# Pairing of the next layer's modulation-weight chunks inside the feed-forward weight stream, and spreading the next layer's parameter loads over feed-forward blocks

A Trainium2 kernel in raw Bass, reviewed for correctness before it was run.

## The reference

~~~python
import jax, jax.numpy as jnp
from jax import lax
import numpy as np
D_MODEL = 2048
BATCH = 1
SEQ = 128
DEPTH = 2
DEC_BATCH = 1
DEC_SEQ = 128
PAST_LEN = 128
GRID_W = 64
D_MIX = D_MODEL
HEAD_DIM = 128
N_HEADS = (D_MIX // 2) // HEAD_DIM
N_KV_HEADS = 2
GROUP = N_HEADS // N_KV_HEADS
D_ATTN = N_HEADS * HEAD_DIM
D_KV = N_KV_HEADS * HEAD_DIM
ROPE_THETA = 10000.0
Q_BLOCK = 128
D_CONV = D_MIX // 4
CONV_WIDTH = 3
D_RWKV = D_MIX // 4
RWKV_HEAD = 64
RWKV_HEADS = D_RWKV // RWKV_HEAD
DECAY_RANK = 32
A_RANK = 32
GATE_RANK = 96
D_RWKV_IN = 3 * D_RWKV + DECAY_RANK + A_RANK + GATE_RANK
D_IN = D_ATTN + 2 * D_KV + 3 * D_CONV + D_RWKV_IN
SPLIT_IN = [D_ATTN, D_ATTN + D_KV, D_ATTN + 2 * D_KV, D_ATTN + 2 * D_KV + D_CONV,
            D_ATTN + 2 * D_KV + 2 * D_CONV, D_ATTN + 2 * D_KV + 3 * D_CONV]
SPLIT_RWKV = [D_RWKV, 2 * D_RWKV, 3 * D_RWKV, 3 * D_RWKV + DECAY_RANK,
              3 * D_RWKV + DECAY_RANK + A_RANK]
D_FF = -(-(8 * D_MODEL) // (3 * 256)) * 256
N_MOD = 6
EPS = 1e-6
GN_EPS = 64e-5
kernel_name = 'hybrid_dit_parallel_heads_step'
def rmsnorm(x, g):
    xf = x.astype(jnp.float32)
    y = xf * lax.rsqrt(jnp.mean(xf * xf, axis=-1, keepdims=True) + EPS)
    return (y * g.astype(jnp.float32)).astype(x.dtype)
def axial_rope(n):
    rows = n // GRID_W
    row = jnp.repeat(jnp.arange(rows), GRID_W).astype(jnp.float32)
    col = jnp.tile(jnp.arange(GRID_W), rows).astype(jnp.float32)
    half = HEAD_DIM // 2
    inv = 1.0 / (ROPE_THETA ** (jnp.arange(0, half, 2, dtype=jnp.float32) / half))
    ar = row[:, None] * inv
    ac = col[:, None] * inv
    ang = jnp.concatenate([ar, ar, ac, ac], axis=-1)
    return jnp.cos(ang), jnp.sin(ang)
def apply_rope(x, cos, sin):
    x1, x2, x3, x4 = jnp.split(x, 4, axis=-1)
    rot = jnp.concatenate([-x2, x1, -x4, x3], axis=-1)
    cos = cos[None, :, None, :].astype(x.dtype)
    sin = sin[None, :, None, :].astype(x.dtype)
    return x * cos + rot * sin
def shift_prev(u):
    return jnp.pad(u, ((0, 0), (1, 0), (0, 0)))[:, :-1]
def shift_next(u):
    return jnp.pad(u, ((0, 0), (0, 1), (0, 0)))[:, 1:]
def short_conv(u, w):
    return shift_prev(u) * w[0] + u * w[1] + shift_next(u) * w[2]
def attention(q, k, v):
    b, n = q.shape[:2]
    nb = n // Q_BLOCK
    qb = q.reshape(b, nb, Q_BLOCK, N_KV_HEADS, GROUP, HEAD_DIM).swapaxes(0, 1)
    scale = HEAD_DIM ** -0.5
    def block(qi):
        s = jnp.einsum('bqkgd,bskd->bkgqs', qi, k).astype(jnp.float32) * scale
        p = jax.nn.softmax(s, axis=-1).astype(v.dtype)
        return jnp.einsum('bkgqs,bskd->bqkgd', p, v)
    o = lax.map(block, qb)
    return o.swapaxes(0, 1).reshape(b, n, D_ATTN)
def rwkv_scan(r, w, k, v, kk, a, s0, reverse):
    xs = tuple(t.swapaxes(0, 1) for t in (r, w, k, v, kk, a))
    def step(S, inp):
        r_t, w_t, k_t, v_t, kk_t, a_t = inp
        sa = jnp.einsum('bhij,bhj->bhi', S, -kk_t)
        S = (S * w_t[:, :, None, :] + sa[..., None] * (kk_t * a_t)[:, :, None, :]
             + v_t[..., None] * k_t[:, :, None, :])
        return S, jnp.einsum('bhij,bhj->bhi', S, r_t)
    S, y = lax.scan(step, s0, xs, reverse=reverse)
    return y.swapaxes(0, 1), S
def rwkv_mixer(u, s0, P, l):
    dt = u.dtype
    b, n = u.shape[:2]
    u = u + P['rwkv_mu'][l] * (0.5 * (shift_prev(u) + shift_next(u)) - u)
    u = u.astype(jnp.float32)
    r, k, v, xw, xa, xg = jnp.split(u, SPLIT_RWKV, axis=-1)
    def hs(t):
        return t.reshape(b, n, RWKV_HEADS, RWKV_HEAD)
    def f(name):
        return P[name][l].astype(jnp.float32)
    g = jax.nn.sigmoid(xg) @ f('rwkv_g_up')
    kk = hs(k * f('rwkv_k_k'))
    kk = kk * lax.rsqrt(jnp.sum(kk * kk, axis=-1, keepdims=True) + 1e-12)
    rh, vh = hs(r), hs(v)
    r_k = f('rwkv_r_k')
    s0 = s0.astype(jnp.float32)
    ys, bonuses, states = [], [], []
    for d in range(2):
        w = -jax.nn.softplus(-(f('rwkv_w0')[d] + jnp.tanh(xw) @ f('rwkv_w_up')[d])) - 0.5
        decay = jnp.exp(-jnp.exp(w))
        a = jax.nn.sigmoid(f('rwkv_a0')[d] + xa @ f('rwkv_a_up')[d])
        kd = hs(k * (1.0 + (a - 1.0) * f('rwkv_k_a')))
        yd, Sd = rwkv_scan(rh, hs(decay), kd, vh, kk, hs(a), s0[:, d], reverse=(d == 1))
        ys.append(yd)
        bonuses.append(jnp.sum(rh * kd * r_k, axis=-1, keepdims=True) * vh)
        states.append(Sd)
    y = ys[0] + ys[1]
    mean = jnp.mean(y, axis=-1, keepdims=True)
    var = jnp.mean(jnp.square(y - mean), axis=-1, keepdims=True)
    yn = ((y - mean) * lax.rsqrt(var + GN_EPS)).reshape(b, n, D_RWKV) * f('rwkv_ln_g') + f('rwkv_ln_b')
    out = (yn + (bonuses[0] + bonuses[1]).reshape(b, n, D_RWKV)) * g
    return out.astype(dt), jnp.stack(states, axis=1)
def layer(x, mod, P, l, rope, ctx_k, ctx_v, s0):
    b, n = x.shape[:2]
    sh_a, sc_a, g_a, sh_f, sc_f, g_f = jnp.split(mod, N_MOD, axis=-1)
    ng = P['norm_g'][l]
    h = rmsnorm(x, ng[0]) * (1 + sc_a) + sh_a
    proj = h @ P['w_in'][l]
    q, k, v, cb, cc, ch, ur = jnp.split(proj, SPLIT_IN, axis=-1)
    q = rmsnorm(q.reshape(b, n, N_HEADS, HEAD_DIM), P['q_norm'][l])
    k = rmsnorm(k.reshape(b, n, N_KV_HEADS, HEAD_DIM), P['k_norm'][l])
    v = v.reshape(b, n, N_KV_HEADS, HEAD_DIM)
    if rope is None:
        keys, vals = k, v
    else:
        q = apply_rope(q, rope[0], rope[1])
        k = apply_rope(k, rope[0], rope[1])
        keys = jnp.concatenate([k, ctx_k], axis=1)
        vals = jnp.concatenate([v, ctx_v], axis=1)
    attn = attention(q.reshape(b, n, N_KV_HEADS, GROUP, HEAD_DIM), keys, vals)
    conv = cb * short_conv(cc * ch, P['conv_w'][l])
    rw, S = rwkv_mixer(ur, s0, P, l)
    o = jnp.concatenate([attn, conv, rw], axis=-1) @ P['w_out'][l]
    x = x + g_a * rmsnorm(o, ng[1])
    h = rmsnorm(x, ng[2]) * (1 + sc_f) + sh_f
    ff = (jax.nn.silu(h @ P['w_gate'][l]) * (h @ P['w_up'][l])) @ P['w_down'][l]
    x = x + g_f * rmsnorm(ff, ng[3])
    return x, k, v, S
def setup_inputs(seed: int = 0) -> dict:
    key = jax.random.key(seed)
    ks = jax.random.split(key, 32)
    def nrm(i, shape, scale):
        return jax.random.normal(ks[i], shape, jnp.float32) * scale
    L, D = DEPTH, D_MODEL
    return {
        'x_prompt': nrm(0, (BATCH, SEQ, D), 1.0),
        'x_sample': nrm(1, (DEC_BATCH, DEC_SEQ, D), 1.0),
        'cache_k': nrm(2, (DEC_BATCH, L, PAST_LEN, N_KV_HEADS, HEAD_DIM), 1.0),
        'cache_v': nrm(3, (DEC_BATCH, L, PAST_LEN, N_KV_HEADS, HEAD_DIM), 1.0),
        'state_rwkv': nrm(4, (DEC_BATCH, L, 2, RWKV_HEADS, RWKV_HEAD, RWKV_HEAD), 0.1),
        'c': nrm(5, (DEC_BATCH, D), 1.0),
        'c_ctx': nrm(6, (D,), 1.0),
        'w_ada': nrm(7, (L, D, N_MOD * D), D ** -0.5),
        'b_ada': nrm(8, (L, N_MOD * D), 0.01),
        'norm_g': 1.0 + nrm(9, (L, 4, D), 0.05),
        'w_in': nrm(10, (L, D, D_IN), D ** -0.5),
        'q_norm': 1.0 + nrm(11, (L, HEAD_DIM), 0.05),
        'k_norm': 1.0 + nrm(12, (L, HEAD_DIM), 0.05),
        'conv_w': nrm(13, (L, CONV_WIDTH, D_CONV), CONV_WIDTH ** -0.5),
        'rwkv_mu': 0.5 + nrm(14, (L, D_RWKV_IN), 0.1),
        'rwkv_w0': nrm(15, (L, 2, D_RWKV), 1.0),
        'rwkv_w_up': nrm(16, (L, 2, DECAY_RANK, D_RWKV), 0.1),
        'rwkv_a0': nrm(17, (L, 2, D_RWKV), 0.1),
        'rwkv_a_up': nrm(18, (L, 2, A_RANK, D_RWKV), 0.1),
        'rwkv_g_up': nrm(19, (L, GATE_RANK, D_RWKV), GATE_RANK ** -0.5),
        'rwkv_k_k': 0.85 + nrm(20, (L, D_RWKV), 0.02),
        'rwkv_k_a': 1.0 + nrm(21, (L, D_RWKV), 0.02),
        'rwkv_r_k': nrm(22, (L, RWKV_HEADS, RWKV_HEAD), 0.1),
        'rwkv_ln_g': 1.0 + nrm(23, (L, D_RWKV), 0.05),
        'rwkv_ln_b': nrm(24, (L, D_RWKV), 0.01),
        'w_out': nrm(25, (L, D_MIX, D), D_MIX ** -0.5),
        'w_gate': nrm(26, (L, D, D_FF), D ** -0.5),
        'w_up': nrm(27, (L, D, D_FF), D ** -0.5),
        'w_down': nrm(28, (L, D_FF, D), D_FF ** -0.5),
    }
def reference(x_prompt, x_sample, cache_k, cache_v, state_rwkv, c, c_ctx, w_ada, b_ada, norm_g,
              w_in, q_norm, k_norm, conv_w, rwkv_mu, rwkv_w0, rwkv_w_up, rwkv_a0, rwkv_a_up,
              rwkv_g_up, rwkv_k_k, rwkv_k_a, rwkv_r_k, rwkv_ln_g, rwkv_ln_b, w_out, w_gate, w_up,
              w_down):
    P = {'norm_g': norm_g, 'w_in': w_in, 'q_norm': q_norm, 'k_norm': k_norm, 'conv_w': conv_w,
         'rwkv_mu': rwkv_mu, 'rwkv_w0': rwkv_w0, 'rwkv_w_up': rwkv_w_up, 'rwkv_a0': rwkv_a0,
         'rwkv_a_up': rwkv_a_up, 'rwkv_g_up': rwkv_g_up, 'rwkv_k_k': rwkv_k_k,
         'rwkv_k_a': rwkv_k_a, 'rwkv_r_k': rwkv_r_k, 'rwkv_ln_g': rwkv_ln_g,
         'rwkv_ln_b': rwkv_ln_b, 'w_out': w_out, 'w_gate': w_gate, 'w_up': w_up,
         'w_down': w_down}
    xp = x_prompt
    s_zero = jnp.zeros((xp.shape[0], 2, RWKV_HEADS, RWKV_HEAD, RWKV_HEAD), jnp.float32)
    ks, vs, ss = [], [], []
    for l in range(DEPTH):
        mod = (jax.nn.silu(c_ctx) @ w_ada[l] + b_ada[l])[None, None, :]
        xp, k_l, v_l, s_l = layer(xp, mod, P, l, None, None, None, s_zero)
        ks.append(k_l)
        vs.append(v_l)
        ss.append(s_l.astype(x_prompt.dtype))
    new_k = jnp.stack(ks, axis=1)
    new_v = jnp.stack(vs, axis=1)
    new_rwkv = jnp.stack(ss, axis=1)
    rope = axial_rope(x_sample.shape[1])
    xs = x_sample
    for l in range(DEPTH):
        mod = (jax.nn.silu(c) @ w_ada[l] + b_ada[l])[:, None, :]
        xs, _, _, _ = layer(xs, mod, P, l, rope, cache_k[:, l], cache_v[:, l], state_rwkv[:, l])
    return (xp, xs, new_k, new_v, new_rwkv)
_drawn_inputs = setup_inputs
def setup_inputs(seed=0):
    import zlib
    import numpy as np
    out = dict(_drawn_inputs(seed))
    spreads = {}
    factors = {'state_rwkv': 8.0, 'q_norm': 8.0, 'rwkv_ln_g': 6.694, 'rwkv_ln_b': 54.455}
    for name, (base, spread) in spreads.items():
        noise = np.random.default_rng([zlib.crc32(name.encode()), seed]).standard_normal(out[name].shape)
        drawn = base * np.exp(spread * noise) if base else spread * noise
        out[name] = __import__('jax').numpy.asarray(drawn.astype(out[name].dtype))
    for name, factor in factors.items():
        out[name] = (out[name] * factor).astype(out[name].dtype)
    return out
~~~

## The kernel before

This version passed the check below.

Parts that the change does not touch are left out, as marked.

~~~python
from contextlib import ExitStack
import numpy as np
import concourse.bass as bass
from concourse import mybir
F32 = mybir.dt.float32
F32R = mybir.dt.float32r
U32 = mybir.dt.uint32
ALU = mybir.AluOpType
ACT = mybir.ActivationFunctionType
AX = mybir.AxisListType.X
P = 128
LAYERS = 2
D = 2048
KT = D // P
NW = 512
HD = 128
NH, NKV = 8, 2
D_QK = (NH + NKV) * HD
D_ATT = D_QK + NKV * HD
D_CONV = 512
D_RW = 512
RW_HEADS, RH = 8, 64
FT = D_RW // P
OFF_CONV = D_ATT
OFF_RW = OFF_CONV + 3 * D_CONV
RANK, GATE_RANK = 32, 96
D_RWIN = 3 * D_RW + 2 * RANK + GATE_RANK
D_IN = OFF_RW + D_RWIN
D_FF = 5632
EPS, GN_EPS, KK_EPS = 1e-6, 64e-5, 1e-12
ALPHA = float(np.exp(-0.5))
SCALE = float(HD) ** -0.5
HALF = P // 2
LEVELS = 6
CPT = KT // 2
LEAD = 4
SLOTS = 2 * LEAD
WIN_TILES = -(-D_IN // NW)
WIN_LAST = D_IN - (WIN_TILES - 1) * NW
OUT_TILES = D // NW
FF_TILES = D_FF // NW
Q_ADA01 = 0
Q_WIN = Q_ADA01 + 8 * 2
Q_ADA2 = Q_WIN + WIN_TILES * 2
Q_WOUT = Q_ADA2 + 16 * 2
Q_FFN = Q_WOUT + OUT_TILES * 2
Q_LAYER = Q_FFN + FF_TILES * 6
ADA_EARLY = 8
FFN_CHUNKS = 3 * CPT
C_ID, C_BO, C_BM, C_LV = 0, 128, 256, 384
C_I2 = C_LV + LEVELS * HALF
C_TRI = C_I2 + HALF
C_COS = C_TRI + 2 * 256
C_SIN = C_COS + P
C_SELT = C_SIN + P
C_ONE = C_SELT + 2
C_HALF = C_ONE + P
C_ALL = C_HALF + 1
COL_MU, COL_W0, COL_A0, COL_KK, COL_KA, COL_RK, COL_LG, COL_LB, COL_CV = 0, 14, 22, 30, 34, 38, 42, 46, 50
ROWS_P = 62
COL_NG = ROWS_P
COL_B = COL_NG + 4 * KT
COLS = COL_B + 6 * KT
VSTEPS, FSTEPS = 68, 27
BARS = 7
S_WOUT = WIN_TILES * 2
S_FFN = S_WOUT + OUT_TILES * 2
S_LAYER = S_FFN + FF_TILES * 6
# ... lines 69 to 97 left out
def hybrid_trunk(nc, A, O):
    ctx = ExitStack()
    with ctx:
        def sb(name, shape, dt=F32, at=ctx):
            return at.enter_context(nc.sbuf_tensor(name, shape, dt))
        def sem(name):
            return ctx.enter_context(nc.semaphore(name))
# ... lines 105 to 128 left out
        bank = [ctx.enter_context(nc.psum_tensor(f"bank{i}", [P, NW], F32)) for i in range(8)]
# ... lines 130 to 147 left out
        with ExitStack() as ph:
            uT = sb("uT", [P, 14, 2, 130], F32, ph)
            with ExitStack() as ph2:
# ... lines 151 to 166 left out
                KR = sb("KR", [P, 2, 2, 2, P], F32, ph2)
                be = sb("be", [P, 2, 2, P], F32, ph2)
                ga = sb("ga", [P, 2, 2, P], F32, ph2)
                AE = sb("AE", [P, 2, 4, 256], F32, ph2)
                BF = sb("BF", [P, 2, 4, 256], F32, ph2)
                AC = sb("AC", [P, 2, 4, HALF], F32, ph2)
                X = sb("X", [P, 2, 4, P], F32, ph2)
# ... lines 174 to 196 left out
        CT = tmp3[:].rearrange("p n g t -> p (n g t)")[:, 0:8 * HALF].rearrange("p (d s t) -> p d s t", d=2, s=4)
        U = ga[:].rearrange("p d g t -> p (d g t)").rearrange("p (d s t) -> p d s t", d=2, s=4)
        Rs = sa_[:, 2:4].rearrange("p d g t -> p (d g) t")
        SA = be[:].rearrange("p d g t -> p (d g) t")
# ... lines 201 to 238 left out
        ff_s, ff_g, ff_u, ff_T, ff_hi, ff_lo, dn_out = (sem(n) for n in (
            "ff_s", "ff_g", "ff_u", "ff_T", "ff_hi", "ff_lo", "dn_out"))
        ENDS = {"pe": end_pe, "act": end_act, "dve": end_dve, "pool": end_pool}
        AB_BANK = (((4, 5), (6, 0)), ((1, 2), (3, 4)))
        halves = ((slice(0, HALF), slice(HALF, P)), (slice(HALF, P), slice(0, HALF)))
        def ffn_base(l, j):
            return l * Q_LAYER + Q_FFN - 2 + 6 * j + (2 * min(j - 1, ADA_EARLY) if l + 1 < LAYERS else 0)
        def ada_in(l, j):
            return l + 1 < LAYERS and 1 <= j <= ADA_EARLY
        def place(l, j, i):
            if i >= FFN_CHUNKS:
                j, i = j + 1, i - FFN_CHUNKS
            return ffn_base(l, j) * 4 + i + (i // 3 if ada_in(l, j) else 0)
        def settle(eng):
            eng.sem_inc(passed, 1)
        def phase_end(eng, who, l, k):
            settle(eng)
            eng.drain().then_inc(ENDS[who], 1)
            for name, s in ENDS.items():
                if name != who:
                    eng.wait_ge(s, l * BARS + k + 1)
            settle(eng)
        class Steps:
            def __init__(self, eng, s, per):
                self.eng, self.s, self.per, self.n = eng, s, per, 0
# ... lines 264 to 275 left out
        def kept(eng, v):
            return v if isinstance(v, int) else eng.snap(v)
        def col1(c):
            return col[:, c:c + 1]
        def dyn(ap, start, size):
            return ap[:, bass.ds(start, size)]
        block = ctx.enter_context(nc.Block())
        @block.sync
        def _(sp):
# ... lines 285 to 288 left out
            sp.dma_start(x[:, 1, :], A["x_sample"][0]).then_inc(x_in, 16)
            def load(q, c, src, width=NW):
                sp.wait_ge(chunk_used, q * 4 + (c + 1))
                sp.dma_start(rawW[:, c % SLOTS, :, 0:width], src).then_inc(raw_full[c % SLOTS], 16)
            def load_tile(q, w, n0, width=NW):
                for c in range(CPT):
                    load(q, c, w[:, 2 * c:2 * c + 2, bass.ds(n0, width)], width)
            def load_down(q, w, j):
                for c in range(2 * OUT_TILES):
                    n0 = (c // 2) * NW
                    load(q, c, w[:, bass.ds(j * 4 + 2 * (c % 2), 2), n0:n0 + NW])
            for l in range(LAYERS):
                wada, win, wout, wgate, wup, wdown = (A[n][l].rearrange("(k p) n -> p k n", p=P) for n in (
# ... lines 302 to 313 left out
                load_tile(ql + Q_FFN, wgate, 0)
                load_tile(ql + Q_FFN + 2, wup, 0)
                if l + 1 < LAYERS:
                    wnext = A["w_ada"][l + 1].rearrange("(k p) n -> p k n", p=P)
                    for j in range(1, FF_TILES):
                        for i in range(FFN_CHUNKS):
                            c = i % CPT
                            if i < 2 * CPT:
                                src = (wgate, wup)[i // CPT][:, 2 * c:2 * c + 2, j * NW:(j + 1) * NW]
                            else:
                                src = wdown[:, (j - 1) * 4 + 2 * (c % 2):(j - 1) * 4 + 2 * (c % 2) + 2, (c // 2) * NW:(c // 2 + 1) * NW]
                            load(0, place(l, j, i), src)
                            if ada_in(l, j) and i % 3 == 2:
                                a = i // 3
                                load(0, place(l, j, i) + 1, wnext[:, 2 * a:2 * a + 2, (j - 1) * NW:j * NW])
                else:
                    with sp.Fori(1, FF_TILES) as j:
                        qb = ql + (Q_FFN - 2) + j * 6
                        load_tile(qb, wgate, j * NW)
                        load_tile(qb + 2, wup, j * NW)
                        load_down(qb + 4, wdown, j - 1)
                load_down(ffn_base(l, FF_TILES - 1) + 6, wdown, FF_TILES - 1)
        @block.scalar
        def _(act):
            def hi(q, c0, c1, width=NW):
                for c in range(c0, c1):
                    act.wait_ge(raw_full[c % SLOTS], q * 8 + 16 * (c // SLOTS + 1))
                    act.wait_ge(chunk_used, q * 4 + (c + 1 + SLOTS - LEAD))
                    act.activation(hiW[:, c % LEAD, :, 0:width], rawW[:, c % SLOTS, :, 0:width],
                                   ACT.Copy).then_inc(hi_ready, 1)
            def tile_done(q):
                act.wait_ge(chunk_used, q * 4 + (CPT + SLOTS))
            def evac(q, out, b, width=NW):
                tile_done(q)
                act.activation(out, bank[b][:, 0:width], ACT.Copy).then_inc(evac_s, 1)
            def squares(xs, src):
                for g in range(2):
                    act.activation(xs[:, g], src[:, g], ACT.Square, accum_out=ss[:, g:g + 1]).then_inc(sq_in, 1)
            def norm(it, tf, sh):
                act.wait_ge(nt_m, it + 1)
# ... lines 354 to 357 left out
                        if kq:
                            act.wait_ge(nt_lo, it * 8 + b)
                        for j in range(4):
                            k = 4 * kq + j
                            e = act.activation(tf[:, 1, j * P:(j + 1) * P], bank[5 + b % 4][:, j * P:(j + 1) * P], ACT.Identity,
                                               bias=modT[:, sh, k, 1:2], scale=modT[:, sh + 1, k, 1:2])
                        e.then_inc(nt_fa, 1)
                        act.wait_ge(nt_f, it * 4 + (kq + 1))
                    else:
                        act.wait_ge(nt_fa, it * 4 + (kq + 1))
                    act.activation(actH[:, 4 * kq:4 * kq + 4, g * P:(g + 1) * P],
                                   tf[:, b % 2].rearrange("p (k t) -> p k t", k=4), ACT.Copy).then_inc(nt_hi, 1)
            def parameters(l):
                act.wait_ge(prm_zero, l + 1)
                put = lambda dst, src: act.dma_start(dst, src).then_inc(par_rows, 16)
                row = lambda ap: ap.rearrange("(r c) -> r c", c=P)
                mu = A["rwkv_mu"][l]
                put(prm[0:12, 0, :], row(mu[0:12 * P]))
                put(prm[12:13, 0, 0:64], mu[12 * P:12 * P + 64].unsqueeze(0))
                put(prm[13:14, 0, 0:GATE_RANK], mu[12 * P + 64:D_RWIN].unsqueeze(0))
                for c, name in ((COL_W0, "rwkv_w0"), (COL_A0, "rwkv_a0")):
                    put(prm[c:c + 8, 0, :], A[name][l].rearrange("d (r c) -> (d r) c", c=P))
                for c, name in ((COL_KK, "rwkv_k_k"), (COL_KA, "rwkv_k_a"), (COL_LG, "rwkv_ln_g"), (COL_LB, "rwkv_ln_b")):
                    put(prm[c:c + 4, 0, :], row(A[name][l]))
                put(prm[COL_RK:COL_RK + 4, 0, :], A["rwkv_r_k"][l].rearrange("(r a) b -> r (a b)", a=2))
                put(prm[COL_CV:COL_CV + 12, 0, :], A["conv_w"][l].rearrange("w (r c) -> (w r) c", c=P))
                put(prm[0:64, 1, :], A["norm_g"][l].rearrange("n (r c) -> (n r) c", c=P))
                put(prm[0:96, 2, :], row(A["b_ada"][l]))
                put = lambda dst, src: act.dma_start(dst, src).then_inc(par_tabs, 16)
                put(wla[0:32], A["rwkv_w_up"][l].rearrange("d r n -> r d n"))
                put(wla[32:64], A["rwkv_a_up"][l].rearrange("d r n -> r d n"))
                put(wg[:], A["rwkv_g_up"][l])
                put(ctxk[:], A["cache_k"][0][l])
                put(ctxv[:], A["cache_v"][0][l])
                put(qkw[:, 0], A["q_norm"][l].partition_broadcast(P))
                put(qkw[:, 1], A["k_norm"][l].partition_broadcast(P))
                for d in range(2):
                    put(s0all[:, d], A["state_rwkv"][0][l][d].rearrange("(f h) i j -> (h i) f j", h=2))
            def win(l, i0, i1):
                qw, sw = l * Q_LAYER + Q_WIN, l * (WIN_TILES + OUT_TILES)
                for i in range(i0, i1):
                    t = i // CPT
                    width = WIN_LAST if t == WIN_TILES - 1 else NW
                    act.wait_ge(raw_full[i % SLOTS], qw * 8 + 16 * (t + 1))
                    act.wait_ge(chunk_used, qw * 4 + (i + 1 + SLOTS - LEAD))
                    act.activation(hiW[:, i % LEAD, :, 0:width], rawW[:, i % SLOTS, :, 0:width],
                                   ACT.Copy).then_inc(hi_ready, 1)
                    if i >= CPT + LEAD - 1 and i % CPT == LEAD - 1:
                        win_out(l, t - 1)
            def win_out(l, t):
                n0, width = t * NW, WIN_LAST if t == WIN_TILES - 1 else NW
                act.wait_ge(chunk_used, (l * Q_LAYER + Q_WIN) * 4 + (t * CPT + CPT + SLOTS))
                act.activation(proj[:, 1, n0:n0 + width], bank[(1, 3)[t % 2]][:, 0:width], ACT.Copy).then_inc(evac_s, 1)
            def heads_in(l, g):
# ... lines 412 to 455 left out
            def rwkv(l):
# ... lines 457 to 459 left out
                with act.Fori(0, FT) as f:
                    it = kept(act, l * FT + f)
                    qa = kept(act, l * Q_LAYER + Q_ADA2 + f * 8)
                    act.activation(wS[:], wla[:, :, bass.ds(f * P, P)], ACT.Copy)
                    act.activation(gS[:], wg[:, bass.ds(f * P, P)], ACT.Copy).then_inc(rw_stage, 1)
                    act.wait_ge(rw_lo, it + 1)
                    act.wait_ge(rw_lr, it + 1)
# ... lines 467 to 485 left out
                    part = bass.ds(f * 3, 3)
                    act.activation(actH[:, part], mixF[:, part], ACT.Copy).then_inc(mix_hi, 1)
                    act.wait_ge(rw_R, it + 1)
                    act.activation(Rs, bank[6][:].rearrange("p (n i) -> p n i", n=4), ACT.Copy).then_inc(rw_Rs, 1)
# ... lines 490 to 520 left out
                    act.wait_ge(rw_o, it + 1)
                    act.activation(actH[:, bass.ds(f + 12, 1), :], yy[0].unsqueeze(1), ACT.Copy).then_inc(rw_hi, 1)
                    act.wait_ge(st_out, it * 32 + 32)
                    settle(act)
            def ffn(l):
                ql = l * Q_LAYER
                def gate(q, j):
                    tile_done(q)
                    for g in range(2):
                        act.activation(sg[:, g], bank[g][:], ACT.Sigmoid).then_inc(ff_s, 1)
                def turned(j):
                    for g in range(2):
                        act.wait_ge(ff_T, l * (2 * FF_TILES) + j * 2 + (g + 1))
                        act.activation(ffH[:, :, g * P:(g + 1) * P],
                                       bank[4 + g][:].rearrange("p (k t) -> p k t", k=4), ACT.Copy).then_inc(ff_hi, 1)
                def high(j, i0, i1):
                    for i in range(i0, i1):
                        at = place(l, j, i)
                        before = place(l, j, i - LEAD) if i >= LEAD else at - LEAD
                        act.wait_ge(raw_full[at % SLOTS], 16 * (at // SLOTS + 1))
                        act.wait_ge(chunk_used, before + 1 + SLOTS)
                        act.activation(hiW[:, i % LEAD], rawW[:, at % SLOTS], ACT.Copy).then_inc(hi_ready, 1)
                hi(ql + Q_FFN, 4, 12)
                gate(ql + Q_FFN, 0)
                hi(ql + Q_FFN + 2, 4, 12 if not ada_in(l, 1) else 8)
                if l + 1 < LAYERS:
                    high(1, 0, 4)
                    for j in range(1, FF_TILES):
                        high(j, 4, 12)
                        act.wait_ge(ff_u, l * FF_TILES + j)
                        act.wait_ge(chunk_used, place(l, j, CPT - 1) + 1 + SLOTS)
                        for g in range(2):
                            act.activation(sg[:, g], bank[g][:], ACT.Sigmoid).then_inc(ff_s, 1)
                        turned(j - 1)
                        high(j, 12, 28)
                else:
                    with act.Fori(1, FF_TILES) as j:
                        qb = act.snap(ql + (Q_FFN - 2) + j * 6)
                        hi(qb, 4, 12)
                        act.wait_ge(ff_u, l * FF_TILES + j)
                        gate(qb, j)
                        turned(j - 1)
                        hi(qb + 2, 4, 12)
                        hi(qb + 4, 4, 12)
                turned(FF_TILES - 1)
                hi(ffn_base(l, FF_TILES - 1) + 6, 4, 8)
            act.wait_ge(c_in, 32)
            act.activation(csf[0:2 * KT, 1], csf[0:2 * KT, 0], ACT.Sigmoid).then_inc(cs_done, 1)
            act.wait_ge(cs_done, 4)
            csv = csR[:, 0:2 * KT].rearrange("p (k c) -> p c k", c=2)
            act.activation(csv, bank[0][:, 0:2 * KT].rearrange("p (g k) -> p g k", g=2), ACT.Copy).then_inc(cs_done, 1)
            act.wait_ge(x_in, 32)
            for l in range(LAYERS):
                ql = kept(act, l * Q_LAYER)
                squares(xs, x)
                if l == 0:
                    parameters(l)
                phase_end(act, "act", l, 0)
                win(l, 0, 4)
                norm(l * 2, tf, 0)
                win(l, 4, 33)
                act.wait_ge(par_tabs, l * (9 * 16) + 9 * 16)
                heads_in(l, 0)
                win(l, 33, 35)
                exps(l, 0)
                win(l, 35, 39)
                probs(l, 0)
                win(l, 39, 40)
                heads_out(l, 0)
# ... lines 590 to 612 left out
                hi(ql + Q_WOUT, 0, 4)
                for i in range(2):
                    q = ql + Q_WOUT + i * 4
                    hi(q, 4, 12)
                    evac(q, o[:, 1, 2 * i * NW:(2 * i + 1) * NW], 1)
                    hi(q + 2, 4, 12)
                    evac(q + 2, o[:, 1, (2 * i + 1) * NW:(2 * i + 2) * NW], 3)
                phase_end(act, "act", l, 3)
                squares(xs, o)
                phase_end(act, "act", l, 4)
                squares(xs, x)
                norm(l * 2 + 1, tf, 3)
                if l + 1 < LAYERS:
                    parameters(l + 1)
                ffn(l)
                phase_end(act, "act", l, 5)
                squares(xs, o)
                phase_end(act, "act", l, 6)
            act.dma_start(O["y_prompt"][0], x[:, 0, :]).then_inc(y_out, 16)
            act.dma_start(O["y_sample"][0], x[:, 1, :]).then_inc(y_out, 16)
            act.wait_ge(y_out, 32)
        @block.gpsimd
        def _(pool):
            def power(out, in_):
                n = in_.shape[1]
                return pool.tensor_tensor(out, in_, mhalf.to_broadcast([P, n]), ALU.pow)
            def stats(n, l):
                pool.wait_ge(ms_in, l * 4 + (n + 1))
                power(rstd, ms).then_inc(rs_in, 1)
            pool.wait_ge(con_in, 16)
            pool.memset(s0bd[:], 0.0).then_inc(rw_s0, 1)
            for l in range(LAYERS):
                pool.wait_ge(sq_in, l * 8 + 2)
                settle(pool)
# ... lines 647 to 650 left out
                for g in range(2):
                    pool.tensor_scalar(xs[:, g], x[:, g], rstd[:, g:g + 1], None, ALU.mult).then_inc(xs_in, 1)
                phase_end(pool, "pool", l, 0)
                pool.wait_ge(at_ms, l + 1)
# ... lines 655 to 717 left out
        def _(pe):
            def mm(out, a, b, start=True, stop=True):
                return pe.matmul(out, a, b, start=start, stop=stop, skip_group_check=True)
            def gemm(s, banks, width=NW, normed=None):
                for c in range(CPT):
                    if normed is not None:
                        pe.wait_ge(nt_lo, normed + 2 * (c // 2) + 2)
                    pe.wait_ge(lo_ready, s * 4 + (c + 1))
                    for n in range(2):
                        k = 2 * c + n
                        for g in range(2):
                            out = bank[banks[g]][:, 0:width]
                            Hk, Lk = actH[:, k, g * P:(g + 1) * P], actL[:, k, g * P:(g + 1) * P]
                            mm(out, Hk, hiW[:, c % LEAD, n, 0:width], k == 0, False)
                            mm(out, Hk, loW[:, c % SLOTS, n, 0:width], False, False)
                            e = mm(out, Lk, hiW[:, c % LEAD, n, 0:width], False, k == KT - 1)
                    e.then_inc(chunk_used, 1)
            def free(l, t):
                pe.wait_ge(evac_v, l * (WIN_TILES + OUT_TILES) + (t + 1))
                pe.wait_ge(evac_s, l * (WIN_TILES + OUT_TILES) + (t + 1))
            def ada_chunks(q, c0, c1, b, k0=None):
                for c in range(c0, c1):
                    pe.wait_ge(raw_full[c % SLOTS], q * 8 + 16 * (c // SLOTS + 1))
                    for n in range(2):
                        k = (2 * c if k0 is None else k0) + n
                        strip = 32 * (k % 4)
                        e = mm(bank[b][strip:strip + 32, :], csR[:, 2 * k:2 * k + 32], rawW[:, c % SLOTS, n], k < 4, k >= KT - 4)
                    e.then_inc(chunk_used, 1)
            def turn_rows(rows, b):
                for j in range(4):
                    e = mm(bank[b][:, 2 * j:2 * j + 2], rows[:, j * P:(j + 1) * P], con[:, C_SELT:C_SELT + 2])
                return e
            def ada(q, a):
                for t in range(2):
                    pe.wait_ge(rows_out, a + (t + 1))
                    ada_chunks(q + 2 * t, 0, CPT, 2 * t)
                for t in range(2):
                    pe.wait_ge(rows_out, a + (t + 3))
                    turn_rows(rows1[:, t], 4 + t).then_inc(ada_post, 1)
            def residual(it, part):
                pe.wait_ge(rg_m, it + 1)
                for g in range(2):
                    for n in range(4):
                        for j in range(4):
                            e = mm(bank[4 * g + n][:, j * P:(j + 1) * P],
                                   modT[:, part, 4 * n + j, g:g + 1].broadcast_to([P, P]), ident)
                        e.then_inc(rg_T, 1)
            def norm(it, xs):
# ... lines 766 to 774 left out
            def win(l, i0, i1):
                sl = l * S_LAYER
                for i in range(i0, i1):
# ... lines 778 to 784 left out
                    for n in range(2):
                        k = 2 * c + n
                        for g in range(2):
# ... lines 788 to 791 left out
                            e = mm(out, Lk, hiW[:, i % LEAD, n, 0:width], False, k == KT - 1)
                    e.then_inc(chunk_used, 1)
            def evacuated(l, t):
                pe.wait_ge(evac_v, l * (WIN_TILES + OUT_TILES) + (t + 3))
                pe.wait_ge(evac_s, l * (WIN_TILES + OUT_TILES) + (t + 3))
            def heads_in(l, g):
# ... lines 798 to 803 left out
                if g == 0:
                    pe.wait_ge(par_tabs, l * (9 * 16) + 9 * 16)
                else:
                    pe.wait_ge(at_oa, it)
# ... lines 808 to 833 left out
            def heads_out(l, g):
                it = l * 2 + g
                evacuated(l, 2)
                for v in range(NKV):
                    pe.wait_ge((at_pa, at_pv)[v], it + 1)
                    for k in range(g + 1):
                        V = proj[:, g, D_QK + v * HD:D_QK + (v + 1) * HD] if k == 0 else ctxv[:, v]
# ... lines 841 to 1022 left out
            def ffn(l):
# ... lines 1024 to 1034 left out
                def down(s, j):
                    pe.wait_ge(ff_hi, l * (2 * FF_TILES) + (j * 2 + 2))
                    pe.wait_ge(ff_lo, l * (2 * FF_TILES) + (j * 2 + 2))
                    pe.wait_ge(ff_g, l * FF_TILES + FF_TILES if isinstance(j, int) and j == FF_TILES - 1 else l * FF_TILES + (j + 2))
                    for n in range(4):
                        if n >= 2:
                            pe.wait_ge(dn_out, l * (4 * FF_TILES) + (j * 4 + (n + 3)))
                        for c in range(2):
                            i = 2 * n + c
                            pe.wait_ge(lo_ready, s * 4 + (i + 1))
                            for m in range(2):
                                k = 2 * c + m
                                for g in range(2):
                                    e = products(bank[(0 if n % 2 == 0 else 4) + g][:], ffH[:, k, g * P:(g + 1) * P],
                                                 ffL[:, k, g * P:(g + 1) * P], (i, m), i % SLOTS, k == 0, k == 3)
                            e.then_inc(chunk_used, 1)
                def block_with_ada(j):
                    for i in range(FFN_CHUNKS):
                        at = place(l, j, i)
                        if i == 0:
                            pe.wait_ge(ff_g, l * FF_TILES + j)
# ... lines 1056 to 1059 left out
                        if i == 2 * CPT:
                            pe.wait_ge(ff_hi, l * (2 * FF_TILES) + j * 2)
                            pe.wait_ge(ff_lo, l * (2 * FF_TILES) + j * 2)
                            pe.wait_ge(ff_g, l * FF_TILES + (j + 1))
                        if i >= 2 * CPT and i % 2 == 0:
                            n = (i - 2 * CPT) // 2
                            if n >= 2:
                                pe.wait_ge(dn_out, l * (4 * FF_TILES) + ((j - 1) * 4 + (n + 3)))
                        pe.wait_ge(lo_ready, (sl + S_FFN - 2 + 6 * j) * 4 + (i + 1))
                        for m in range(2):
                            for g in range(2):
                                if i < 2 * CPT:
                                    k, H, L, b, last = 2 * (i % CPT) + m, actH, actL, 2 * (i // CPT), KT - 1
                                else:
                                    k, H, L, b, last = 2 * (i % 2) + m, ffH, ffL, (0, 4)[((i - 2 * CPT) // 2) % 2], 3
                                e = products(bank[b + g][:], H[:, k, g * P:(g + 1) * P], L[:, k, g * P:(g + 1) * P],
                                             (i, m), at % SLOTS, k == 0, k == last)
                        e.then_inc(chunk_used, 1)
                        if i % 3 == 2 and ada_in(l, j):
                            if i == 2:
                                pe.wait_ge(rows_out, 2 + 8 + (j - 1))
                            ada_chunks(0, at + 1, at + 2, 6, 2 * (i // 3))
                        if i == 2 * CPT - 1 and ada_in(l, j - 1):
                            turn_rows(rows1[:, 0], 7).then_inc(ada_post, 1)
                gemm(sl + S_FFN, (0, 1), normed=l * 16 + 8)
                gemm(sl + (S_FFN + 2), (2, 3))
                if l + 1 < LAYERS:
                    for j in range(1, FF_TILES):
                        block_with_ada(j)
                else:
                    with pe.Fori(1, FF_TILES) as j:
                        sb_ = pe.snap(sl + (S_FFN - 2) + j * 6)
                        pe.wait_ge(ff_g, l * FF_TILES + j)
                        pe.wait_ge(dn_out, l * (4 * FF_TILES) + j * 4 - 1)
# ... lines 1094 to 1100 left out
                down(sl + (S_FFN + 4 + 6 * (FF_TILES - 1)), FF_TILES - 1)
            pe.sem_inc(chunk_used, SLOTS)
            pe.sem_inc(lv_U, 2)
            pe.wait_ge(con_in, 16)
# ... lines 1105 to 1163 left out
        def _(dve):
            S = Steps(dve, vsteps, VSTEPS)
            R = Steps(dve, fsteps, FSTEPS)
            TT, TS, STT = dve.tensor_tensor, dve.tensor_scalar, dve.scalar_tensor_tensor
            def lo(s, c0, c1, width=NW):
                for c in range(c0, c1):
                    dve.wait_ge(hi_ready, s * 4 + (c + 1))
# ... lines 1171 to 1173 left out
            def tile_done(q):
                dve.wait_ge(chunk_used, q * 4 + (CPT + SLOTS))
            def evac(q, out, b, width=NW):
                tile_done(q)
# ... lines 1178 to 1187 left out
            def scaled(it, xs):
# ... lines 1189 to 1191 left out
                for g in range(2):
                    TS(xs[:, g], x[:, g], rstd[:, g:g + 1], None, ALU.mult).then_inc(xs_in, 1)
            def norm(it, tf, sh, ng):
                bias = lambda p: col[:, COL_B + p * KT:COL_B + (p + 1) * KT].unsqueeze(2).broadcast_to([P, KT, 2])
# ... lines 1196 to 1198 left out
                TT(modT[:, sh + 1], modT[:, sh + 1],
                   col[:, COL_NG + ng * KT:COL_NG + (ng + 1) * KT].unsqueeze(2).broadcast_to([P, KT, 2]), ALU.mult).then_inc(nt_m, 1)
                dve.wait_ge(nt_m, it + 1)
                def low(b):
# ... lines 1203 to 1207 left out
                for b in range(0, 8, 2):
# ... lines 1209 to 1218 left out
                    low(b + 1)
            def residual(it, part, ng):
                cols = lambda c: col[:, c:c + KT].unsqueeze(2).broadcast_to([P, KT, 2])
                S.step(TT(modT[:, part], modT[:, part], cols(COL_B + part * KT), ALU.add))
                TT(modT[:, part], modT[:, part], cols(COL_NG + ng * KT), ALU.mult).then_inc(rg_m, 1)
                dve.wait_ge(sq_in, it * 4 + 4)
                TS(ms, ss, 1.0 / D, EPS, ALU.mult, ALU.add).then_inc(ms_in, 1)
# ... lines 1226 to 1243 left out
            def win_out(l, t):
                n0, width = t * NW, WIN_LAST if t == WIN_TILES - 1 else NW
                dve.wait_ge(chunk_used, (l * Q_LAYER + Q_WIN) * 4 + (t * CPT + CPT + SLOTS))
                dve.tensor_copy(proj[:, 0, n0:n0 + width], bank[(0, 2)[t % 2]][:, 0:width]).then_inc(evac_v, 1)
            raw_heads = lambda g: proj[:, g, 0:D_QK].rearrange("p (h d) -> p h d", d=HD)
# ... lines 1249 to 1284 left out
            def maxima(l, g):
# ... lines 1286 to 1291 left out
                S.sync()
                TS(qst[:, 40:48], qst[:, 30:38], -SCALE, None, ALU.mult).then_inc(at_mx, 1)
            def sums(l, g):
                nk = P if g == 0 else 2 * P
# ... lines 1296 to 1332 left out
            def rwkv(l):
# ... lines 1334 to 1346 left out
                with dve.Fori(0, FT) as f:
# ... lines 1348 to 1373 left out
                    dve.wait_ge(rw_nrm, it + 1)
                    TS(flat(nrm[:]), bank[0][:, 0:256], KK_EPS, None, ALU.add).then_inc(rw_ns, 1)
                    R.sync()
                    mid = cs[:, :, :, 64:65].rearrange("p d g o -> p d (g o)")
                    TS(amid[:, 0:4].rearrange("p (d g) -> p d g", d=2), mid, ALPHA, None, ALU.mult)
                    TS(amid[:, 4:8].rearrange("p (d g) -> p d g", d=2), mid, -ALPHA, None, ALU.mult).then_inc(rw_c, 1)
                    dve.wait_ge(rw_aa, it + 1)
                    for d in range(2):
# ... lines 1382 to 1464 left out
                    dve.wait_ge(rw_var, it + 1)
                    TS(y2, bank[2][:, 256:512], GN_EPS, None, ALU.add).then_inc(rw_vs, 1)
                    dve.wait_ge(rw_vr, it + 1)
                    R.step(dve.reciprocal(y3, y3))
# ... lines 1469 to 1478 left out
            def ffn(l):
# ... lines 1480 to 1503 left out
                def down(q, n):
                    dve.wait_ge(chunk_used, q * 4 + (2 * n + 2 + SLOTS))
                    add_down(n)
                def down_all(q, s, last=False):
# ... lines 1508 to 1511 left out
                def low(j, i0, i1):
                    for i in range(i0, i1):
                        slot = place(l, j, i) % SLOTS
                        dve.wait_ge(hi_ready, (sl + S_FFN - 2 + 6 * j) * 4 + (i + 1))
                        TT(loW[:, slot], rawW[:, slot], hiW[:, i % LEAD].bitcast(F32), ALU.subtract).then_inc(lo_ready, 1)
                def block_with_ada(j):
                    low(j, 4, 12)
                    dve.wait_ge(chunk_used, place(l, j, CPT - 1) + 1 + SLOTS)
                    for g in range(2):
                        dve.wait_ge(ff_s, l * (2 * FF_TILES) + j * 2 + (g + 1))
# ... lines 1522 to 1524 left out
                    low(j, 12, 20)
                    dve.wait_ge(chunk_used, place(l, j, 2 * CPT - 1) + 1 + SLOTS)
                    dve.wait_ge(ff_g, l * FF_TILES + (j + 1))
                    for g in range(2):
                        e = TT(ff[:, g], sg[:, g], bank[2 + g][:], ALU.mult)
                    e.then_inc(ff_u, 1)
                    dve.wait_ge(dn_out, l * (4 * FF_TILES) + (j * 4))
                    for n in range(4):
                        low(j, 20 + 2 * n, 22 + 2 * n)
                        if n == 0 and ada_in(l, j - 1):
                            dve.wait_ge(ada_post, 8 + (j - 1))
                            dve.tensor_copy(mod[:, (j - 2) * 8:(j - 1) * 8], bank[7][:, 0:8])
                        dve.wait_ge(chunk_used, place(l, j, 2 * CPT + 2 * n + 1) + 1 + SLOTS)
                        add_down(n)
                    if ada_in(l, j):
                        dve.wait_ge(chunk_used, place(l, j, FFN_CHUNKS - 1) + 2 + SLOTS)
                        dve.tensor_copy(rows1[:, 0], bank[6][:]).then_inc(rows_out, 1)
                lo(sl + S_FFN, 4, 12)
                gate.base = l * (2 * FF_TILES)
                gate(ql + Q_FFN)
                if l + 1 < LAYERS:
                    lo(sl + (S_FFN + 2), 4, 8)
                    low(1, 0, 4)
                else:
                    lo(sl + (S_FFN + 2), 4, 12)
                up(ql + Q_FFN + 2, 0)
                if l + 1 < LAYERS:
                    for j in range(1, FF_TILES):
                        block_with_ada(j)
# ... lines 1554 to 1577 left out
            for l in range(LAYERS):
                ql = kept(dve, l * Q_LAYER)
                S.start(l)
                if l == 0:
                    dve.memset(prm[:, 0], 0.0).then_inc(prm_zero, 1)
                    with dve.Fori(0, 4) as i:
                        ada(kept(dve, ql + Q_ADA01 + i * 4), i, kept(dve, l * 8 + i * 2))
# ... lines 1585 to 1593 left out
                win(l, 4, 28)
                dve.wait_ge(par_tabs, l * (9 * 16) + 9 * 16)
                head_squares(l)
                head_rows(l, 0)
# ... lines 1598 to 1650 left out
                if l + 1 < LAYERS:
                    dve.memset(prm[:, 0], 0.0).then_inc(prm_zero, 1)
                ffn(l)
                phase_end(dve, "dve", l, 5)
# ... lines 1655 to 1657 left out
INS = ["x_prompt", "x_sample", "cache_k", "cache_v", "state_rwkv", "c", "c_ctx", "w_ada", "b_ada", "norm_g", "w_in",
       "q_norm", "k_norm", "conv_w", "rwkv_mu", "rwkv_w0", "rwkv_w_up", "rwkv_a0", "rwkv_a_up", "rwkv_g_up",
       "rwkv_k_k", "rwkv_k_a", "rwkv_r_k", "rwkv_ln_g", "rwkv_ln_b", "w_out", "w_gate", "w_up", "w_down"]
OUTS = {"y_prompt": (1, P, D), "y_sample": (1, P, D), "new_k": (1, LAYERS, P, NKV, HD), "new_v": (1, LAYERS, P, NKV, HD),
        "new_rwkv": (1, LAYERS, 2, RW_HEADS, RH, RH)}
def build(nc, shapes):
    A = {n: nc.dram_tensor(f"in_{n}", shapes[n], F32, kind="ExternalInput").ap() for n in INS + ["consts"]}
    O = {n: nc.dram_tensor(f"out_{n}", s, F32, kind="ExternalOutput").ap() for n, s in OUTS.items()}
# ... lines 1666 to 1676 left out
~~~

## The change

During layer 0's feed-forward phase the weight ring also carries the next layer's adaptive-modulation weights. The change sends these as two chunks after every sixth feed-forward chunk, where it used to send one after every third, so each group of eight ring slots holds six feed-forward chunks and one modulation pair. The next layer's parameter DMAs, formerly issued in one burst before the feed-forward phase, are split into five parts. One part is issued from the scalar engine in each of blocks 2 to 6.

~~~diff
--- before.py
+++ after.py
@@ -247,9 +247,9 @@
             return l + 1 < LAYERS and 1 <= j <= ADA_EARLY
         def place(l, j, i):
             if i >= FFN_CHUNKS:
                 j, i = j + 1, i - FFN_CHUNKS
-            return ffn_base(l, j) * 4 + i + (i // 3 if ada_in(l, j) else 0)
+            return ffn_base(l, j) * 4 + i + (2 * (i // 6) if ada_in(l, j) else 0)
         def settle(eng):
             eng.sem_inc(passed, 1)
         def phase_end(eng, who, l, k):
             settle(eng)
@@ -322,11 +322,11 @@
                                 src = (wgate, wup)[i // CPT][:, 2 * c:2 * c + 2, j * NW:(j + 1) * NW]
                             else:
                                 src = wdown[:, (j - 1) * 4 + 2 * (c % 2):(j - 1) * 4 + 2 * (c % 2) + 2, (c // 2) * NW:(c // 2 + 1) * NW]
                             load(0, place(l, j, i), src)
-                            if ada_in(l, j) and i % 3 == 2:
-                                a = i // 3
-                                load(0, place(l, j, i) + 1, wnext[:, 2 * a:2 * a + 2, (j - 1) * NW:j * NW])
+                            if ada_in(l, j) and i % 6 == 5:
+                                for a in range(2 * (i // 6), 2 * (i // 6) + 2):
+                                    load(0, place(l, j, i) + 1 + a % 2, wnext[:, 2 * a:2 * a + 2, (j - 1) * NW:j * NW])
                 else:
                     with sp.Fori(1, FF_TILES) as j:
                         qb = ql + (Q_FFN - 2) + j * 6
                         load_tile(qb, wgate, j * NW)
@@ -366,34 +366,39 @@
                     else:
                         act.wait_ge(nt_fa, it * 4 + (kq + 1))
                     act.activation(actH[:, 4 * kq:4 * kq + 4, g * P:(g + 1) * P],
                                    tf[:, b % 2].rearrange("p (k t) -> p k t", k=4), ACT.Copy).then_inc(nt_hi, 1)
-            def parameters(l):
-                act.wait_ge(prm_zero, l + 1)
+            def parameters(l, part):
+                row = lambda ap: ap.rearrange("(r c) -> r c", c=P)
                 put = lambda dst, src: act.dma_start(dst, src).then_inc(par_rows, 16)
-                row = lambda ap: ap.rearrange("(r c) -> r c", c=P)
+                tab = lambda dst, src: act.dma_start(dst, src).then_inc(par_tabs, 16)
                 mu = A["rwkv_mu"][l]
-                put(prm[0:12, 0, :], row(mu[0:12 * P]))
-                put(prm[12:13, 0, 0:64], mu[12 * P:12 * P + 64].unsqueeze(0))
-                put(prm[13:14, 0, 0:GATE_RANK], mu[12 * P + 64:D_RWIN].unsqueeze(0))
-                for c, name in ((COL_W0, "rwkv_w0"), (COL_A0, "rwkv_a0")):
-                    put(prm[c:c + 8, 0, :], A[name][l].rearrange("d (r c) -> (d r) c", c=P))
-                for c, name in ((COL_KK, "rwkv_k_k"), (COL_KA, "rwkv_k_a"), (COL_LG, "rwkv_ln_g"), (COL_LB, "rwkv_ln_b")):
-                    put(prm[c:c + 4, 0, :], row(A[name][l]))
-                put(prm[COL_RK:COL_RK + 4, 0, :], A["rwkv_r_k"][l].rearrange("(r a) b -> r (a b)", a=2))
-                put(prm[COL_CV:COL_CV + 12, 0, :], A["conv_w"][l].rearrange("w (r c) -> (w r) c", c=P))
-                put(prm[0:64, 1, :], A["norm_g"][l].rearrange("n (r c) -> (n r) c", c=P))
-                put(prm[0:96, 2, :], row(A["b_ada"][l]))
-                put = lambda dst, src: act.dma_start(dst, src).then_inc(par_tabs, 16)
-                put(wla[0:32], A["rwkv_w_up"][l].rearrange("d r n -> r d n"))
-                put(wla[32:64], A["rwkv_a_up"][l].rearrange("d r n -> r d n"))
-                put(wg[:], A["rwkv_g_up"][l])
-                put(ctxk[:], A["cache_k"][0][l])
-                put(ctxv[:], A["cache_v"][0][l])
-                put(qkw[:, 0], A["q_norm"][l].partition_broadcast(P))
-                put(qkw[:, 1], A["k_norm"][l].partition_broadcast(P))
-                for d in range(2):
-                    put(s0all[:, d], A["state_rwkv"][0][l][d].rearrange("(f h) i j -> (h i) f j", h=2))
+                if part == 0:
+                    act.wait_ge(prm_zero, l + 1)
+                    put(prm[0:12, 0, :], row(mu[0:12 * P]))
+                    put(prm[12:13, 0, 0:64], mu[12 * P:12 * P + 64].unsqueeze(0))
+                    put(prm[13:14, 0, 0:GATE_RANK], mu[12 * P + 64:D_RWIN].unsqueeze(0))
+                    for c, name in ((COL_W0, "rwkv_w0"), (COL_A0, "rwkv_a0")):
+                        put(prm[c:c + 8, 0, :], A[name][l].rearrange("d (r c) -> (d r) c", c=P))
+                if part == 1:
+                    for c, name in ((COL_KK, "rwkv_k_k"), (COL_KA, "rwkv_k_a"), (COL_LG, "rwkv_ln_g"), (COL_LB, "rwkv_ln_b")):
+                        put(prm[c:c + 4, 0, :], row(A[name][l]))
+                if part == 2:
+                    put(prm[COL_RK:COL_RK + 4, 0, :], A["rwkv_r_k"][l].rearrange("(r a) b -> r (a b)", a=2))
+                    put(prm[COL_CV:COL_CV + 12, 0, :], A["conv_w"][l].rearrange("w (r c) -> (w r) c", c=P))
+                    put(prm[0:64, 1, :], A["norm_g"][l].rearrange("n (r c) -> (n r) c", c=P))
+                    put(prm[0:96, 2, :], row(A["b_ada"][l]))
+                if part == 3:
+                    tab(wla[0:32], A["rwkv_w_up"][l].rearrange("d r n -> r d n"))
+                    tab(wla[32:64], A["rwkv_a_up"][l].rearrange("d r n -> r d n"))
+                    tab(wg[:], A["rwkv_g_up"][l])
+                    tab(ctxk[:], A["cache_k"][0][l])
+                    tab(ctxv[:], A["cache_v"][0][l])
+                if part == 4:
+                    tab(qkw[:, 0], A["q_norm"][l].partition_broadcast(P))
+                    tab(qkw[:, 1], A["k_norm"][l].partition_broadcast(P))
+                    for d in range(2):
+                        tab(s0all[:, d], A["state_rwkv"][0][l][d].rearrange("(f h) i j -> (h i) f j", h=2))
             def win(l, i0, i1):
                 qw, sw = l * Q_LAYER + Q_WIN, l * (WIN_TILES + OUT_TILES)
                 for i in range(i0, i1):
                     t = i // CPT
@@ -535,9 +540,9 @@
                                        bank[4 + g][:].rearrange("p (k t) -> p k t", k=4), ACT.Copy).then_inc(ff_hi, 1)
                 def high(j, i0, i1):
                     for i in range(i0, i1):
                         at = place(l, j, i)
-                        before = place(l, j, i - LEAD) if i >= LEAD else at - LEAD
+                        before = place(l, j, i - LEAD) if i >= LEAD else place(l, j - 1, i + FFN_CHUNKS - LEAD) if j > 1 else at - LEAD
                         act.wait_ge(raw_full[at % SLOTS], 16 * (at // SLOTS + 1))
                         act.wait_ge(chunk_used, before + 1 + SLOTS)
                         act.activation(hiW[:, i % LEAD], rawW[:, at % SLOTS], ACT.Copy).then_inc(hi_ready, 1)
                 hi(ql + Q_FFN, 4, 12)
@@ -551,9 +556,12 @@
                         act.wait_ge(chunk_used, place(l, j, CPT - 1) + 1 + SLOTS)
                         for g in range(2):
                             act.activation(sg[:, g], bank[g][:], ACT.Sigmoid).then_inc(ff_s, 1)
                         turned(j - 1)
-                        high(j, 12, 28)
+                        high(j, 12, 16)
+                        if 2 <= j < 7:
+                            parameters(l + 1, j - 2)
+                        high(j, 16, 28)
                 else:
                     with act.Fori(1, FF_TILES) as j:
                         qb = act.snap(ql + (Q_FFN - 2) + j * 6)
                         hi(qb, 4, 12)
@@ -573,9 +581,10 @@
             for l in range(LAYERS):
                 ql = kept(act, l * Q_LAYER)
                 squares(xs, x)
                 if l == 0:
-                    parameters(l)
+                    for part in range(5):
+                        parameters(l, part)
                 phase_end(act, "act", l, 0)
                 win(l, 0, 4)
                 norm(l * 2, tf, 0)
                 win(l, 4, 33)
@@ -621,10 +630,8 @@
                 squares(xs, o)
                 phase_end(act, "act", l, 4)
                 squares(xs, x)
                 norm(l * 2 + 1, tf, 3)
-                if l + 1 < LAYERS:
-                    parameters(l + 1)
                 ffn(l)
                 phase_end(act, "act", l, 5)
                 squares(xs, o)
                 phase_end(act, "act", l, 6)
@@ -738,9 +745,9 @@
             def ada_chunks(q, c0, c1, b, k0=None):
                 for c in range(c0, c1):
                     pe.wait_ge(raw_full[c % SLOTS], q * 8 + 16 * (c // SLOTS + 1))
                     for n in range(2):
-                        k = (2 * c if k0 is None else k0) + n
+                        k = 2 * c + n if k0 is None else k0 + 2 * (c - c0) + n
                         strip = 32 * (k % 4)
                         e = mm(bank[b][strip:strip + 32, :], csR[:, 2 * k:2 * k + 32], rawW[:, c % SLOTS, n], k < 4, k >= KT - 4)
                     e.then_inc(chunk_used, 1)
             def turn_rows(rows, b):
@@ -1074,12 +1081,12 @@
                                     k, H, L, b, last = 2 * (i % 2) + m, ffH, ffL, (0, 4)[((i - 2 * CPT) // 2) % 2], 3
                                 e = products(bank[b + g][:], H[:, k, g * P:(g + 1) * P], L[:, k, g * P:(g + 1) * P],
                                              (i, m), at % SLOTS, k == 0, k == last)
                         e.then_inc(chunk_used, 1)
-                        if i % 3 == 2 and ada_in(l, j):
-                            if i == 2:
+                        if i % 6 == 5 and ada_in(l, j):
+                            if i == 5:
                                 pe.wait_ge(rows_out, 2 + 8 + (j - 1))
-                            ada_chunks(0, at + 1, at + 2, 6, 2 * (i // 3))
+                            ada_chunks(0, at + 1, at + 3, 6, 4 * (i // 6))
                         if i == 2 * CPT - 1 and ada_in(l, j - 1):
                             turn_rows(rows1[:, 0], 7).then_inc(ada_post, 1)
                 gemm(sl + S_FFN, (0, 1), normed=l * 16 + 8)
                 gemm(sl + (S_FFN + 2), (2, 3))
@@ -1536,9 +1543,9 @@
                             dve.tensor_copy(mod[:, (j - 2) * 8:(j - 1) * 8], bank[7][:, 0:8])
                         dve.wait_ge(chunk_used, place(l, j, 2 * CPT + 2 * n + 1) + 1 + SLOTS)
                         add_down(n)
                     if ada_in(l, j):
-                        dve.wait_ge(chunk_used, place(l, j, FFN_CHUNKS - 1) + 2 + SLOTS)
+                        dve.wait_ge(chunk_used, place(l, j, FFN_CHUNKS - 1) + 3 + SLOTS)
                         dve.tensor_copy(rows1[:, 0], bank[6][:]).then_inc(rows_out, 1)
                 lo(sl + S_FFN, 4, 12)
                 gate.base = l * (2 * FF_TILES)
                 gate(ql + Q_FFN)
~~~

## The check

The check is the build for the chip, then a run in the instruction-level simulator with its race detector on. The run must end, and the outputs must be finite and agree with the reference within bounds. The ways it can end:

A. it passes
B. a data race: two accesses to the same memory (SBUF, PSUM or DRAM) that nothing orders, a PSUM bank conflict among them
C. a semaphore race: a wait that different increments can meet, or an increment or clear that is not ordered with a wait and can change what the wait sees
D. deadlock or hang: instructions wait on each other for ever, whether the build finds the cycle, the simulator stops, or the run times out
E. NaN or inf turns up in an output or on the way
F. wrong values: finite, but they differ from the reference by more than the check allows
G. a read of memory that was never written or still holds another tile's data, or an access out of bounds
H. the build refuses the kernel: no space, an operand or instruction that the hardware rules do not allow, or a check of the builder such as low-precision accumulation
I. the chip stops the program with an error

## The review, before the run

**Stream positions.** `place` now returns `base + i + 2*(i//6)`.
- For i = 0..23 this gives 0..5, 8..13, 16..21 and 24..29, which leaves 6, 7, 14, 15, 22, 23, 30 and 31 for modulation.
- A block stays 32 chunks long, which matches `ffn_base` (6 + 2 half-tiles, times 4).
- The loader writes `place + 1 + a % 2` with `a` in `2*(i//6) .. +1`. That covers a = 0..7 once each, at +1 and +2.
- PE consumes `ada_chunks(0, at + 1, at + 3, 6, 4 * (i // 6))` in the same order.
- `k0 + 2*(c - c0) + n` gives k = 0..3, 4..7, 8..11 and 12..15, and the loaded rows `2a:2a+2` agree. A caller that passes no `k0` keeps `2*c + n`.

**Ring reuse.** A load of chunk c waits for `chunk_used >= c + 1`. With the preset of 8, that means chunk c-8 has been consumed.
- Block bases are multiples of 8, so modulation always lands in slots 6 and 7. PE itself waits for those: `raw_full[c % SLOTS]` at `16*(c//SLOTS+1)`.
- Feed-forward slots are read by ACT (hi) and DVE (lo) before `lo_ready`, so PE's increment covers all three readers.

**hiW reuse.** `high` waits for `place(l, j, i - LEAD) + 1 + SLOTS`, the true previous user of `hiW[i % 4]`.
- Block 1, i = 0..3: `at - LEAD` is base-4..base-1, the last four chunks of the first up tile.
- Later blocks reach their first four chunks as i = 24..27 of the block before, so `before` is `place(j, 20..23)`. The new `j > 1` branch is never taken.

**Deadlock.** The raw slot for chunk i needs feed-forward chunk i-6 or earlier consumed, while hi already needs i-4, so the loader adds no new cycle.
- Tail of a block: DVE `low(24,26)` needs i = 20, 21 consumed, and these need only `add_down(0)`. `low(26,28)` needs i = 22, 23, which need `add_down(1)`. Both precede in DVE order.
- PE at i = 5 waits for `rows_out >= 10 + (j-1)`. DVE makes that copy before it produces low parts 4 and 5 of block j.

**Bank 6 and rows1.** After chunk 31 the count is base + 32 + 8. The DVE wait is `place(23) + 3 + SLOTS` = base + 29 + 3 + 8, which is equal.
- The first new write to bank 6 in a block is still behind the `rows_out` wait.
- k < 4 starts four strips on four separate 32-partition quadrants. The Trainium skill's PSUM page says a start clears one bank over the written quadrants, so the strips do not disturb one another.
- `turn_rows` stays at i = 15, between the previous copy and the next one. Block 9 has no `rows_out` wait in the shown code, but that was so before. Its `lo_ready` waits follow the copy in DVE order.

**Tile-end waits.** These all go through `place`: gate at i = 7 is 9, up at 15 is 19, down ends at 17, 19, 21, 23 are 21, 25, 27, 29. Blocks 9 and 10 and the last down tile have no modulation, and their bases are unchanged.

**Parameters.** `2 <= j < 7` gives parts 0..4 once each.
- Row DMAs: 5 + 4 + 4 = 13, as before. Table DMAs: 5 + 4 = 9, which matches the `9 * 16` waits.
- `prm_zero >= 2` is met by the DVE memset before `ffn(0)`. Only part 0 waits, but parts 1 and 2 follow it in ACT program order.
- The destinations were last read before earlier phase barriers, so writing later is safer for the old readers.
- A `par_rows` reader inside layer 0's feed-forward phase could stall. However, `col` must keep layer 0's values until the residual after that phase, so the transposes for layer 1 belong after it.
- Layer 0 issues all five parts in the old order.

**Numerics.** The k order in each strip and the product order in each bank are unchanged.

**Least trusted.** The hand-kept agreement of SP, ACT, PE and DVE on `place` in a block's last group, where the next block's first chunks are prepared across the final modulation pair. The numbers above close it.

Chances: A 92%, B 2%, C 1%, D 2.5%, E 0.5%, F 1%, G 0.5%, H 0.3%, I 0.2%.

Forecast: A.

## The result

The version passed the check. It also gave the right result on a Trainium2 chip.

## Which parts matter

Each of these was run through the same check:

- the change without its part at lines 251 to 251 (from `return ffn_base(l, j) * 4 + i + (i // 3 if ada_in(l, j) else 0)`) of the kernel before: failed with a data race ("RaceCondition: Single-core race (core 0) / WRITE(rawW) without proper synchronization with prior op WRITE(rawW) that updates raw_full0 to 672, but this WRITE only waited on raw_full0 >= 656. Both are SDMA packets (numbered per (queue, engine) ring, over the whole run, in the order their producers registered them): prior is packets on HWDGE queue of SP (qSPDynamicHW) engines 0,1,2,3,4,5,6,7,8,9,10,11,12,13,14,15 (#332 on engine 0); current is packets on HWDGE queue of SP (qSPDynamicHW) engines 0,1,2,3,4,5,6,7,8,9,10,11,12,13,14,15 (#333 on engine 0): same")
- the change without its part at lines 1078 to 1540 (from `if i % 3 == 2 and ada_in(l, j):`) of the kernel before: failed with a data race ("RaceCondition: Single-core race (core 0) / READ(rawW) without proper synchronization with prior op WRITE(loW) which is DVE instruction #647, but this READ is only synchronized with DVE instructions through #646. / Prior Instruction I-15224 : DVE TensorTensor wait:S[hi_ready]>=132 out=[dt.float32r@loW_set+3072:[[8192, 128], [1, 1024]]] in=[dt.float32@rawW_set+3072:[[8192, 128], [1, 1024]], dt.float32@hiW_set+3072:[[4096, 128], [1, 1024]]] op=AluOpType.subtract  update:S[lo_ready]++1")

## Why

The change moves positions in one ring that four engines index independently, so it holds only if SP, ACT, PE and DVE compute the same position for every chunk they handle. All of them take it from `place`, now `+ (2 * (i // 6) if ada_in(l, j) else 0)`.

**Positions.** In a block with modulation, feed-forward chunks take offsets 0–5, 8–13, 16–21 and 24–29. The loader's `place(l, j, i) + 1 + a % 2` fills 6–7, 14–15, 22–23 and 30–31. Every offset from 0 to 31 is filled exactly once, and the block is still 32 long, as `ffn_base` expects.

The first partial run shows the small slip. With the old `i // 3` term, layer 0, block 1 starts at `ffn_base(0, 1) * 4` = 320.
- Chunk i = 5 sits at 326, so the new loader puts its pair at 327 and 328.
- Chunk i = 6 is also placed at 328. Position 323 gets no load.
- Position 328 is slot 0, fill 328 // 8 + 1 = 42, and 42 * 16 = 672 is the count in the message.
- The second write needs only `chunk_used >= 329`, which vouches for the previous fill, 41 * 16 = 656. Two DMA writes to one slot were therefore unordered.

**Consumer side.** PE takes the pair with `ada_chunks(0, at + 1, at + 3, 6, 4 * (i // 6))`, and each chunk waits for its own slot's `raw_full`.

The second partial run restored the old PE and DVE lines. After i = 2, at position 322, PE would read 323 as modulation. Position 323 is now feed-forward chunk 3, in slot 3.
- The message's DVE instruction waits for `hi_ready` >= 132. That is (28 - 2 + 6) * 4 + 4, so it is `low` with j = 1, i = 3.
- Its offset 3072 is 3 * 1024, again slot 3.
- The message reports a write of `loW` against a read of `rawW`, so the two share bytes: the low part is written over the raw chunk.
- PE had waited on `lo_ready` only through i = 2.

In the full change PE reads a feed-forward slot only after that chunk's `lo_ready`, and no DVE `low` touches a position that holds modulation.

**Slot and hiW reuse.** A load waits `chunk_used >= c + 1`. With the preset of SLOTS this means position c - 8 has been consumed. `high` waits on `place(l, j, i - LEAD) + 1 + SLOTS`, the true last user of `hiW[:, i % LEAD]`. The added `j > 1` branch is never taken, because `high` is called with i < LEAD only for j = 1.

**Bank 6.** The modulation sums stay open from i = 5 to i = 23 while other banks are used. Every start falls at k < 4, one per 32-partition strip, and the new `k0 + 2 * (c - c0) + n` gives k = 0 to 15 in order. DVE copies after `place(l, j, FFN_CHUNKS - 1) + 3 + SLOTS`, which is base + 32 + 8, the whole block. Keeping `+ 2` would let DVE read bank 6 with the last chunk still to come. That slip was not run alone: the second partial run also restores it, but the reported race is at the PE read.

**Parameters.** Parts 0–4 are issued once each by `if 2 <= j < 7`, giving 13 row DMAs and 9 table DMAs as before. The shown readers wait for all nine, `l * (9 * 16) + 9 * 16`. Part 0 waits for `prm_zero`, and parts 1 and 2 follow it in ACT order. No run isolates this half of the change.

**Not settled.** Neither run tests the parameter split, the `+ 3` wait alone, the `high` edit or the `k0` edit. The `par_rows` wait lies in lines left out, so its place is supported by the pass and the chip run, not by shown code. Whether the pairing makes the kernel faster is not shown.

## On a chip

A simulator pass leaves open real DMA and engine timing. The chip also does not guard PSUM state: the Trainium skill's PSUM page says that one group's start clearing another's bits gives wrong numbers and no error. Here the reported Trainium2 run also gave the right result, which supports the four open strips in bank 6 and the later parameter DMAs for that run. That run does not cover other timings.

## The review in hindsight

The forecast of A was right. The deciding step was writing out the offsets, "this gives 0..5, 8..13, 16..21 and 24..29" against the loader's "6, 7, 14, 15, 22, 23, 30 and 31", and then checking that PE takes the same pairs. The two partial runs break exactly that agreement, once in `place` and once on the consumer side.

The place named as least trusted, the hand-kept agreement on `place`, was the right one. Its narrower focus on a block's last group was not where the partial runs failed: both messages count out to the first nine positions of block 1.

One gap: "Feed-forward slots are read by ACT (hi) and DVE (lo) before `lo_ready`" treats DVE as a reader only. The race message shows that the `loW` write lands on the bytes of `rawW`, so DVE is also a writer of the slot. The conclusion stands, because `lo_ready` and then `chunk_used` order that write too.

## What to carry to other kernels

When chunks of a second stream are regrouped inside a shared ring, list the position of every chunk as the loader, each preparing engine and the consumer compute it, and check that each position is filled once and used by the intended reader. A position formula left on the old grouping gave two unordered writes of one slot; a consumer left on the old grouping read a slot with nothing ordering that read after another engine's rewrite of it. Check as well whether a slot is rewritten in place, since an arrived load then does not by itself make the slot safe to read.
